# A change to a kernel

A Trainium2 kernel in raw Bass for eight cores. Each change is traced through the code before it is run; then its result is given, and at the end why.

## The inputs

From the reference program:

~~~python
D_MODEL = 1024
BATCH = 1
SEQ = 1024
DEPTH = 2
N_A_LAYERS = DEPTH // 2
N_B_LAYERS = DEPTH - N_A_LAYERS
HG_HEADS = 8
HG_DK = 128
HG_DV = D_MODEL // HG_HEADS
HG_KEY_WIDTH = HG_HEADS * HG_DK
HG_VAL_WIDTH = HG_HEADS * HG_DV
HG_CHUNK = 64
SWA_Q_HEADS = 16
SWA_KV_HEADS = 4
SWA_GROUP = SWA_Q_HEADS // SWA_KV_HEADS
SWA_HEAD_DIM = 64
SWA_WIDTH = SWA_Q_HEADS * SWA_HEAD_DIM
SWA_KV_WIDTH = SWA_KV_HEADS * SWA_HEAD_DIM
WINDOW = 128
SWA_BLOCK = WINDOW
MEM_TOKENS = 256
MEM_HEADS = 4
MEM_HEAD_DIM = 128
MEM_WIDTH = MEM_HEADS * MEM_HEAD_DIM
ROPE_THETA = 10000.0
NORM_EPS = 1e-6
A_IN_SPLITS = (HG_KEY_WIDTH, HG_KEY_WIDTH, HG_VAL_WIDTH, HG_VAL_WIDTH, MEM_WIDTH, MEM_WIDTH)
B_IN_SPLITS = (SWA_WIDTH, SWA_WIDTH, MEM_WIDTH, MEM_WIDTH)
A_IN_WIDTH = sum(A_IN_SPLITS)
B_IN_WIDTH = sum(B_IN_SPLITS)
A_OUT_WIDTH = HG_VAL_WIDTH + MEM_WIDTH
B_OUT_WIDTH = SWA_WIDTH + MEM_WIDTH
kernel_name = "yoco_hgrn2_swa_sink_memory_trunk"
_drawn_inputs = setup_inputs
def setup_inputs(seed: int = 0) -> dict:
    key = jax.random.key(seed)
    ks = jax.random.split(key, 20)
    def nrm(k, shape, scale):
        return jax.random.normal(k, shape, jnp.float32) * scale
    x = nrm(ks[0], (BATCH, SEQ, D_MODEL), 1.0)
    mem = nrm(ks[1], (BATCH, MEM_TOKENS, D_MODEL), 1.0)
    offsets = jax.random.randint(ks[2], (BATCH, 1), 0, 4096, dtype=jnp.int32)
    positions = offsets + jnp.arange(SEQ, dtype=jnp.int32)[None, :]
    return {
        "x": x,
        "mem": mem,
        "positions": positions,
        "pre_norm_g": 1.0 + nrm(ks[3], (DEPTH, D_MODEL), 0.02),
        "post_norm_g": 1.0 + nrm(ks[4], (DEPTH, D_MODEL), 0.02),
        "mem_norm_g": 1.0 + nrm(ks[5], (DEPTH, D_MODEL), 0.02),
        "w_mem_kv": nrm(ks[6], (DEPTH, D_MODEL, 2 * MEM_WIDTH), D_MODEL ** -0.5),
        "a_w_in": nrm(ks[7], (N_A_LAYERS, D_MODEL, A_IN_WIDTH), D_MODEL ** -0.5),
        "a_lb_logits": nrm(ks[8], (N_A_LAYERS + 1, HG_KEY_WIDTH), 0.5),
        "a_out_norm_g": 1.0 + nrm(ks[9], (N_A_LAYERS, HG_VAL_WIDTH), 0.02),
        "a_w_out": nrm(ks[10], (N_A_LAYERS, A_OUT_WIDTH, D_MODEL), A_OUT_WIDTH ** -0.5),
        "kv_norm_g": 1.0 + nrm(ks[11], (D_MODEL,), 0.02),
        "w_kv_shared": nrm(ks[12], (D_MODEL, 2 * SWA_KV_WIDTH), D_MODEL ** -0.5),
        "b_w_in": nrm(ks[13], (N_B_LAYERS, D_MODEL, B_IN_WIDTH), D_MODEL ** -0.5),
        "b_sinks": nrm(ks[14], (N_B_LAYERS, SWA_Q_HEADS), 0.5),
        "b_w_out": nrm(ks[15], (N_B_LAYERS, B_OUT_WIDTH, D_MODEL), B_OUT_WIDTH ** -0.5),
    }
def setup_inputs(seed=0):
    import zlib
    import numpy as np
    out = dict(_drawn_inputs(seed))
    spreads = {}
    factors = {'mem_norm_g': 7.435, 'a_out_norm_g': 10.677, 'kv_norm_g': 17.197, 'b_sinks': 48.527}
    for name, (base, spread) in spreads.items():
        noise = np.random.default_rng([zlib.crc32(name.encode()), seed]).standard_normal(out[name].shape)
        drawn = base * np.exp(spread * noise) if base else spread * noise
        out[name] = __import__('jax').numpy.asarray(drawn.astype(out[name].dtype))
    for name, factor in factors.items():
        out[name] = (out[name] * factor).astype(out[name].dtype)
    return out
~~~

## The kernel

This version passes the check below. Parts that the changes do not touch are left out, as marked.

~~~python
from contextlib import ExitStack
import numpy as np
import concourse.bass as bass
from concourse import mybir
F32 = mybir.dt.float32
F32R = mybir.dt.float32r
I32 = mybir.dt.int32
U8 = mybir.dt.uint8
ACT = mybir.ActivationFunctionType
ALU = mybir.AluOpType
AX = mybir.AxisListType
CORES = 8
P = 128
D = 1024
SEQ = 1024
KB = D // P
PAST = SEQ - 2 * P
TB = SEQ // P
PB = PAST // P
HALF = 512
HEADS = 8
LEVELS = 8
MT = 256
# ... lines 24 to 26 left out
DH = 64
# ... lines 28 to 37 left out
SEGMENTS = ((slice(0, 2), 0, HALF),)
BANKS = 4
TILE = 32
CHUNK_UNITS = 4
STAGES = (("f0", 1, 6, 4), ("q", 2, 2, 4), ("v0", 1, 8, 4), ("f1", 1, 8, 4), ("v1", 1, 8, 4), ("mq", 1, 2, 4),
          ("gm", 1, 2, 4), ("mk0", 1, 2, 4), ("mv0", 1, 2, 4), ("g", 2, 2, 4), ("out0", 2, 2, 6), ("mk1", 1, 2, 4),
          ("bq0", 1, 1, 4), ("kv", 1, 2, 4), ("bq1", 1, 1, 4), ("bmq", 1, 1, 4), ("mv1", 1, 2, 4), ("bg", 2, 1, 4), ("bgm", 1, 1, 4),
          ("out1", 2, 1, 6))
SOURCES = {"q": ("a_in", 0), "f0": ("a_in", 2), "f1": ("a_in", 3), "v0": ("a_in", 4), "v1": ("a_in", 5),
           "g": ("a_in", 6), "mq": ("a_in", 8), "gm": ("a_in", 9), "out0": ("a_out", 0), "mk0": ("mem_kv", 0),
           "mv0": ("mem_kv", 1), "mk1": ("mem_kv", 2), "mv1": ("mem_kv", 3), "kv": ("kv", 0), "bq0": ("b_in", 0),
           "bq1": ("b_in", 1),
           "bg": ("b_in", 2), "bmq": ("b_in", 4), "bgm": ("b_in", 5), "out1": ("b_out", 0)}
LATE = (0, 1, 2, 3, 8, 9, 10, 11, 4, 5, 6, 7)
LAST = ((0, 0, 4), (1, 0, 4), (0, 4, 8), (1, 4, 8), (0, 8, 12), (1, 8, 12))
def plan():
    job, unit, units = {}, {}, []
    j = 0
    for name, chunks, blocks, per in STAGES:
        job[name], unit[name] = j, len(units)
        j += chunks * blocks
        src, first = SOURCES[name]
# ... lines 60 to 62 left out
        for c in range(chunks):
            units += [(src, (first + c) * per + k // 2) for k in (LATE if name == "out0" else range(2 * per)) if k % 2 == 0]
# ... lines 65 to 74 left out
def build(nc, t):
    ctx = ExitStack()
    with ctx:
# ... lines 78 to 82 left out
        def at(name, kb, shape, dt=F32):
# ... lines 84 to 91 left out
        ident = keep("ident", [P, P])
# ... lines 93 to 113 left out
        rt = keep("rt", [P, TB])
# ... lines 115 to 143 left out
        R = at("R", A1, [P, SEQ])
# ... lines 145 to 171 left out
        MHI = at("MHI", A2, [P, KB, MT], F32R)
        MLO = at("MLO", A2 + 8, [P, KB, MT], F32R)
# ... lines 174 to 209 left out
        S = ctx.enter_context(nc.psum_tensor("S", [P, BANKS, HALF], F32))
        s_pre, s_first, s_const = sem("s_pre"), sem("s_first"), sem("s_const")
# ... lines 212 to 219 left out
        s_side = sem("s_side")
# ... lines 221 to 226 left out
        s_xhi, s_xlo, s_xsq, s_xacc, s_r, s_rt = (sem(n) for n in ("s_xhi", "s_xlo", "s_xsq", "s_xacc", "s_r", "s_rt"))
# ... lines 228 to 287 left out
        def f_bank(h, half):
            return side(("f2", half)) if h == 2 else bank(f_job(h, half))
        def f_read(ins, h, half):
            if h == 2:
                side_read(ins, ("f2", half))
# ... lines 293 to 300 left out
        def side(name):
            return S[:, side_use[name] % BANKS, :]
        def side_full(eng, name):
            eng.wait_ge(s_side, side_use[name] + 1)
        def side_read(ins, name):
            ins.then_inc(s_side_read[side_use[name] % BANKS], 1)
# ... lines 307 to 312 left out
        def _(pe):
            mm = nc.tensor.matmul
            n_used = [0]
            def begin(name):
                n = len(side_use)
                side_use[name] = n
                if n >= BANKS:
                    pe.wait_ge(s_side_read[n % BANKS], n // BANKS)
                return S[:, n % BANKS, :]
            def turn(name, blocks, wait):
                wait()
                out = begin(name)
                for i, b in enumerate(blocks):
                    ins = nc.tensor.transpose(out[:, i * P:(i + 1) * P], b, ident[:, :])
                ins.then_inc(s_side, 1)
# ... lines 328 to 331 left out
            def jobs(members, unit, last=True, order=range(KB), ready=None, between={}):
# ... lines 333 to 335 left out
                for n, k in enumerate(order):
# ... lines 337 to 342 left out
                    for j, hi, lo in members:
                        mm(bank(j), hi(k), wh, start=(n == 0), stop=False)
                        mm(bank(j), hi(k), wl, start=False, stop=False)
                        ins = mm(bank(j), lo(k), wh, start=False, stop=end)
# ... lines 347 to 352 left out
                    for work in between.get(n, ()):
                        work()
            def head_job(j, unit, col, last, between={}):
                for k in range(KB):
# ... lines 357 to 359 left out
                    for half in range(2):
                        if k == 0:
                            job_taken(pe, j + half - BANKS)
                        mm(bank(j + half), wh, xhi[half][:, k, :], start=(k == 0), stop=False)
                        mm(bank(j + half), wh, xlo[half][:, k, :], start=False, stop=False)
                        ins = mm(bank(j + half), wl, xhi[half][:, k, :], start=False, stop=(k == KB - 1))
                        if k == KB - 1:
                            ins.then_inc(s_job, 1)
                            if last:
                                unit_freed[u] = (s_job, j + 2)
                        elif last and half == 1 and k % 2 == 1:
                            release(u, ins)
                    for work in between.get(k, ()):
                        work()
            def x_of(parts, tb):
                half, c = tb // 4, tb % 4 * P
                return lambda k: parts[half][:, k, c:c + P]
            def win(tensor, w):
                return lambda k: tensor[:, k, w * P:(w + 1) * P]
            def sums():
                pe.wait_ge(s_set, 2)
                pe.wait_ge(s_xacc, 4)
                for half in range(2):
                    mm(side(("ss", half)), ones[:, :], SQ[:, 1, 0, half * HALF:(half + 1) * HALF], start=True, stop=True)\
# ... lines 384 to 391 stand in the diff
                mm(Z[:, 0, 0:P], ones[:, :], ones[:, :], start=True, stop=True)
            for name in (("ss", 0), ("ss", 1), ("f2", 0), ("f2", 1)):
                begin(name)
            w0 = [(w_hi[0][:, 0, h * P:(h + 1) * P], w_lo[0][:, 0, h * P:(h + 1) * P]) for h in range(3)]
            pe.wait_ge(s_w_hi_half, 1)
            for half, high, low in ((0, s_xhi_half, s_xlo_half), (1, s_xhi, s_xlo)):
                pe.wait_ge(high, 1)
                for h in range(3):
                    mm(f_bank(h, half), w0[h][0], xhi[half][:, 0, :], start=True, stop=False)
                pe.wait_ge(low, 1)
                for h in range(3):
                    mm(f_bank(h, half), w0[h][0], xlo[half][:, 0, :], start=False, stop=False)
                pe.wait_ge(s_w_lo_half, 1)
                for h in range(3):
                    mm(f_bank(h, half), w0[h][1], xhi[half][:, 0, :], start=False, stop=False)
            for k in range(1, KB):
                u = UNIT["f0"] + k // 2
                parts = [(h, half, slice(h * P, (h + 1) * P)) for h in range(3) for half in range(2)]
# ... lines 410 to 412 left out
                for h, half, c in parts:
                    mm(f_bank(h, half), wh[:, c], xhi[half][:, k, :], start=False, stop=False)
                pe.wait_ge(s_xlo, k + 1)
                for h, half, c in parts:
                    mm(f_bank(h, half), wh[:, c], xlo[half][:, k, :], start=False, stop=False)
# ... lines 418 to 420 left out
                for h, half, c in parts:
                    ins = mm(f_bank(h, half), wl[:, c], xhi[half][:, k, :], start=False, stop=(k == KB - 1))
                    if k == KB - 1:
                        ins.then_inc(s_side if h == 2 else s_job, 1)
            head_job(f_job(3, 0), UNIT["f0"], 3 * P, last=True, between={2: [rt_turn(0)], 4: [rt_turn(1)]})
            def q_job(ch, between):
                for i in range(2):
                    job_taken(pe, JOB["q"] + 2 * ch + i - BANKS)
                for part in range(2):
                    for k in range(KB):
# ... lines 431 to 433 left out
                        for i in range(2):
                            j = JOB["q"] + 2 * ch + i
                            out = bank(j)[:, part * 2 * P:(part + 1) * 2 * P]
                            c = (2 * i + part) * P
                            wh, wl = w_hi[slot(u)][:, k % 2, c:c + P], w_lo[slot(u)][:, k % 2, c:c + P]
                            mm(out, wh, xh, start=(k == 0), stop=False)
                            mm(out, wh, xl, start=False, stop=False)
                            ins = mm(out, wl, xh, start=False, stop=(k == KB - 1))
                            if part and k == KB - 1:
                                ins.then_inc(s_job, 1)
                        if part and k == KB - 1:
                            unit_freed[u] = (s_job, JOB["q"] + 2 * ch + 2)
                        elif part and k % 2:
                            release(u, ins)
                        for work in between.get(KB * part + k, ()):
                            work()
            def kd_turn(h):
                def work():
                    for part, tbs in enumerate((range(4), range(4, PB))):
# ... lines 453 to 463 stand in the diff
                def work():
                    pe.wait_ge(s_fk, 4 * b + 4)
                    pe.wait_ge(s_q, 2 * b + 2)
                    out = begin(("dg", b, w))
                    tiles(out, TILE, T[:, w, b, 0], T[:, 1 - w, b, 1]).then_inc(s_side, 1)
                return work
            def level(b, l):
                def work():
# ... lines 472 to 478 stand in the diff
                    job_taken(pe, JOB[f"v{b}"] + TB - 1)
                    pe.wait_ge(s_flip, 1)
                    out = begin(("vr", b))
                    mm(out, flip[:, :], VW[:, 1, b * HALF:(b + 1) * HALF], start=True, stop=True).then_inc(s_side, 1)
                return work
            def state(b):
                def work():
                    for tb in range(PB):
                        job_taken(pe, JOB[f"v{b}"] + tb)
                    side_taken(pe, *[("kd", 4 * b + i, part) for i in range(4) for part in range(2)])
                    out = begin(("st", b))
                    for i in range(4):
                        for tb in range(PB):
                            ins = mm(out[:, i * P:(i + 1) * P], KDT[:, i, tb, :], VP[:, tb, i * P:(i + 1) * P],
                                     start=(tb == 0), stop=(tb == PB - 1))
                    ins.then_inc(s_side, 1)
                return work
            def mix(b, w):
                def work():
                    for tb in range(PB, TB):
                        job_taken(pe, JOB[f"v{b}"] + tb)
                    side_taken(pe, ("lv", b, LEVELS - 2), ("lv", b, LEVELS - 1), ("st", b))
                    if w:
                        side_taken(pe, ("vr", b))
                    pe.wait_ge(s_qc, b + 1)
                    out = begin(("o", b, w))
                    for i in range(4):
                        h = 4 * b + i
                        o = out[:, i * P:(i + 1) * P]
                        mm(o, PT[:, i, w, :], VW[:, w, h * P:(h + 1) * P], start=True, stop=False)
                        if w == 1:
                            mm(o, PT2[:, i, :], VW[:, 0, h * P:(h + 1) * P], start=False, stop=False)
                        ins = mm(o, T[:, 1, b, 1 - w, i, :], ST[:, i, :], start=False, stop=True)
                    ins.then_inc(s_side, 1)
                return work
            q_job(0, {9: [kd_turn(0)]})
            q_job(1, {5: [kd_turn(1)], 13: [kd_turn(2)]})
# ... lines 516 to 532 stand in the diff
            def mq_turn(i):
                def work():
                    turn(("mq", i), [MQT0[:, w, (2 * i + h) * P:(2 * i + h + 1) * P] for h in range(2) for w in range(2)],
                         lambda: (job_taken(pe, JOB["mq"]), job_taken(pe, JOB["mq"] + 1)))
                return work
            def km_turn(layer, i):
                def work():
                    turn(("km", layer, i), [KMT[:, mb, (2 * i + h) * P:(2 * i + h + 1) * P]
                                            for h in range(2) for mb in range(2)],
                         lambda: (job_taken(pe, JOB[f"mk{layer}"]), job_taken(pe, JOB[f"mk{layer}"] + 1)))
                return work
            def mem_scores(w, i):
                def work():
                    side_taken(pe, ("km", w // 2, i), ("mqb",) if w == 2 else ("mq", i))
                    out = begin(("ms", w, i))
                    for a in range(2):
                        h = 2 * i + a
                        q = MQB[:, h, :] if w == 2 else MQ[:, h, w * P:(w + 1) * P]
                        ins = mm(out[:, a * MT:(a + 1) * MT], q, (KTB if w == 2 else KT)[:, h, :], start=True, stop=True)
                    ins.then_inc(s_side, 1)
                return work
            def mem_turn(w, i):
                def work():
                    p = PMB if w == 2 else PM[:, w]
                    turn(("mp", w, i), [p[:, 2 * i + a, k * P:(k + 1) * P] for a in range(2) for k in range(2)],
                         lambda: side_taken(pe, ("ms", w, i)))
                return work
            def mem_mix(w):
                def work():
# ... lines 562 to 564 left out
                    out = begin(("mo", w))
                    for h in range(MH):
                        for k in range(2):
                            p = PTMB[:, h, k, :] if w == 2 else PTM[:, w, h, k, :]
                            ins = mm(out[:, h * P:(h + 1) * P], p, VM[:, k, h * P:(h + 1) * P], start=(k == 0), stop=(k == 1))
                    ins.then_inc(s_side, 1)
                return work
            def o_turn(i):
                def work():
                    src = [O[:, w, (2 * i + k) * P:(2 * i + k + 1) * P] if i < 4 else
                           OM[:, w, (2 * (i - 4) + k) * P:(2 * (i - 4) + k + 1) * P] for k in range(2) for w in range(2)]
                    turn(("oT", i), src, lambda: side_taken(pe, ("mo", 0), ("mo", 1)) if i >= 4 else pe.wait_ge(s_gate, 2 + 2 * (i // 2)))
                return work
            def pair(name, lhs_hi, lhs_lo, between, ready=None, ch=0, units=4, order=range(KB)):
                jobs([(JOB[name] + 2 * ch + w, win(lhs_hi, w), win(lhs_lo, w)) for w in range(2)], UNIT[name] + units * ch,
                     between=between, ready=ready, order=order)
# ... lines 581 to 587 stand in the diff
                                   6: [mem_scores(1, 0)], 7: [mem_scores(1, 1)]})
            pair("g", *xw, {3: [mem_turn(0, 0)], 4: [mem_turn(0, 1)], 6: [mem_turn(1, 0)], 7: [mem_turn(1, 1)]})
            pair("g", *xw, {1: [mem_mix(0)], 2: [mem_mix(1)], 4: [o_turn(4)], 5: [o_turn(5)], 6: [o_turn(0)], 7: [o_turn(1)]}, ch=1)
            pair("out0", OHI, OLO, {6: [o_turn(2)], 7: [o_turn(3)]}, ready=lambda k: side_taken(pe, ("oT", k // 2)), units=6,
                 order=LATE)
            def h_turn(w, i):
                def work():
                    turn(("h", w, i), [HN[:, w, (4 * i + k) * P:(4 * i + k + 1) * P] for k in range(4)],
                         lambda: pe.wait_ge(s_hn, 2 - w))
                return work
            for w in (1, 0):
                jobs([(out0_job(w, 1), win(OHI, w), win(OLO, w))], UNIT["out0"] + 6, last=(w == 0), order=LATE,
                     between={} if w else {9: [h_turn(1, 0)], 10: [h_turn(1, 1)]})
            pair("mk1", MHI, MLO, {}, ready=lambda k: pe.wait_ge(s_mlo, KB + k + 1))
            def k_turn():
                turn(("k",), [KR[:, w, a * P:(a + 1) * P] for a in range(2) for w in range(2)], lambda: pe.wait_ge(s_kr, 2))
            def bq_turn(ch):
                def work():
                    turn(("bq", ch), [QR[:, ch, i].rearrange("p o d -> p (o d)") for i in range(4)],
                         lambda: pe.wait_ge(s_qr, ch + 1))
                return work
            def scores(ch, m):
                def work():
                    side_taken(pe, ("k",), ("bq", ch))
                    out = [begin(("sc", ch, m, o)) for o in range(2)]
                    for i in range(2):
                        for o in range(2):
                            rows = slice(o * DH, (o + 1) * DH)
                            ins = mm(out[o][:, i * 2 * P:(i + 1) * 2 * P], QT[rows, ch, 2 * m + i, :], KTS[rows, ch, :],
                                     start=True, stop=True)
                            if i:
                                ins.then_inc(s_side, 1)
                return work
            def p_turn(ch, i):
                def work():
                    turn(("sp", ch, i), [SM[ch][:, i, o, k * P:(k + 1) * P] for o in range(2) for k in range(2)],
                         lambda: pe.wait_ge(s_sexp, ch + 1))
                return work
            def swa_mix(ch):
                def work():
                    side_taken(pe, *[("sp", ch, i) for i in range(4)])
                    out = begin(("so", ch))
                    for k in range(2):
                        for o in range(2):
                            ins = mm(out[o * DH:(o + 1) * DH, :], KV[:, k, 2 * P + (2 * ch + o) * DH:2 * P + (2 * ch + o + 1) * DH],
                                     PTS[:, ch, :, o, k, :], start=(k == 0), stop=(k == 1))
                    ins.then_inc(s_side, 1)
                return work
            def mqb_turn():
                turn(("mqb",), [MQB0[:, h * P:(h + 1) * P] for h in range(MH)], lambda: job_taken(pe, JOB["bmq"]))
            def gb_turn(ch):
                def work():
                    turn(("gbT", ch), [GB[:, ch * HALF + i * P:ch * HALF + (i + 1) * P] for i in range(4)],
                         lambda: pe.wait_ge(s_gb, ch + 1))
                return work
            def om_turn():
                turn(("obT", 2), [OBT[:, D + k * P:D + (k + 1) * P] for k in range(4)], lambda: side_taken(pe, ("mo", 2)))
            def own(tensor):
                return lambda k: tensor[:, k, :]
            def single(name, ch, between, ready=None):
                jobs([(JOB[name] + ch, own(BHI), own(BLO))], UNIT[name] + 4 * ch, between=between, ready=ready)
            s_, p_ = scores, p_turn
# ... lines 650 to 657 stand in the diff
            for ch in range(2):
                job_taken(pe, JOB["out1"] + ch - BANKS)
            u = UNIT["out1"]
            for ch, lo, hi in LAST:
                out = bank(JOB["out1"] + ch)
                for k in range(lo, hi):
                    split(pe, u)
                    if k < 8:
                        pe.wait_ge(s_oblo, k // 4 + 1)
                    else:
                        side_taken(pe, ("obT", 2))
                    wh, wl = w_hi[slot(u)][:, k % 2, :], w_lo[slot(u)][:, k % 2, :]
                    mm(out, OBHI[:, k, :], wh, start=(k == 0), stop=False)
                    mm(out, OBHI[:, k, :], wl, start=False, stop=False)
                    ins = mm(out, OBLO[:, k, :], wh, start=False, stop=(k == OB - 1))
                    if k == OB - 1:
# ... lines 674 to 680 left out
        def _(sp):
            def load(u):
                slot_free(sp, u)
                src, i = UNITS[u]
                if gathered(u):
                    rows = i - i % 2
                    for o in range(2):
                        sp.dma_start(w_raw[slot(u)][o * DH:(o + 1) * DH, :, :],
                                     t[src][rows + o].rearrange("(j d) m n -> d j m n", j=2)[:, :, i % 2, :])\
# ... lines 690 to 706 left out
            for dst, src in ((lb2[:, :, :], "lb"), (ident[:, :], "ident")):
                sp.dma_start(dst, t[src]).then_inc(s_first, 16)
# ... lines 709 to 740 left out
        def _(act):
            A = nc.scalar.activation
            steps = Steps(act, s_act_step)
            def w_high(first, end):
                for u in range(first, end):
# ... lines 746 to 751 left out
            def token_rms(half):
                side_full(act, ("ss", half))
                r = R[:, half * HALF:(half + 1) * HALF]
                side_read(A(r, side(("ss", half)), ACT.Ln, scale=1.0 / D, bias=eps_c[:, :]), ("ss", half))
                side_taken(act, ("ss", half))
                A(r, r, ACT.Exp, scale=-0.5).then_inc(s_r, 1)
# ... lines 758 to 815 left out
            def kd_copy(h):
                if h == 4:
                    side_full(act, ("st", 0))
                for part, (lo, hi) in enumerate(((0, 4), (4, PB))):
                    side_full(act, ("kd", h, part))
                    side_read(A(KDT[:, h % 4, lo:hi, :], side(("kd", h, part))[:, 0:(hi - lo) * P], ACT.Copy), ("kd", h, part))
            def v_copy(b, tb):
# ... lines 823 to 829 left out
                job_read(A(dst, bank(j), ACT.Copy, scale=rt[:, tb:tb + 1]), j)
# ... lines 831 to 844 left out
            def turned_copy(b):
                side_full(act, ("vr", b))
                side_read(A(VW[:, 1, b * HALF:(b + 1) * HALF], side(("vr", b)), ACT.Copy), ("vr", b))
            def o_copy(b, w):
                side_full(act, ("o", b, w))
                s = side(("o", b, w))
# ... lines 851 to 946 left out
            def mq_copy(w):
                j = JOB["mq"] + w
                job_full(act, j)
                job_read(A(MQT0[:, w, :], bank(j), ACT.Copy, scale=rt[:, 6 + w:7 + w]), j)
# ... lines 951 to 956 left out
            def m_high(layer):
# ... lines 958 to 960 left out
                for k in range(KB):
                    A(MHI[:, k, :], MT0[:, k, :], ACT.Copy, scale=mem_col[:, layer, k:k + 1]).then_inc(s_mhi, 1)
# ... lines 963 to 970 left out
            def copy_side(dst, name):
                side_full(act, name)
                side_read(A(dst, side(name), ACT.Copy), name)
            def mem_exp(w, i):
                act.wait_ge(s_mmax, 2 * w + i + 1)
                p = PMB[:, :, :] if w == 2 else PM[:, w]
                for a in range(2):
                    h = 2 * i + a
                    ins = A(p[:, h, :], side(("ms", w, i))[:, a * MT:(a + 1) * MT], ACT.Exp, scale=MEM_SCALE,
                            bias=mmax[:, w, h:h + 1], accum_out=mden[:, w, h:h + 1])
                side_read(ins, ("ms", w, i))
# ... lines 982 to 992 left out
            def o_high(i):
                side_full(act, ("oT", i))
                s = side(("oT", i)).rearrange("p (k m) -> p k m", k=2)
# ... lines 996 to 1012 left out
            for i in range(2):
                copy_side(MQ[:, 2 * i:2 * i + 2, :], ("mq", i))
# ... lines 1015 to 1065 left out
            def h_high(w, i):
                side_full(act, ("h", w, i))
                s = side(("h", w, i))
# ... lines 1069 to 1095 left out
            def swa_exp(ch):
# ... lines 1097 to 1102 left out
                c = slice(8 * ch, 8 * ch + 8)
# ... lines 1104 to 1116 left out
            def om_high():
                side_full(act, ("obT", 2))
                A(OBHI[:, 8:OB, :], side(("obT", 2)), ACT.Copy).then_inc(s_ohi, 1)
# ... lines 1120 to 1129 left out
            copy_job(MQB0[:, :], JOB["bmq"])
# ... lines 1131 to 1135 left out
            mem_copy(VM, "mv1", 0)
            mem_copy(VM, "mv1", 1)
# ... lines 1138 to 1164 left out
        def _(dve):
# ... lines 1166 to 1168 left out
            COPY = nc.vector.tensor_copy
            steps = Steps(dve, s_dve_step)
            def w_low(first, end):
                for u in range(first, end):
                    dve.wait_ge(s_w_hi, u + 1)
                    TT(w_lo[slot(u)][:, :, :], w_raw[slot(u)][:, :, :], w_hi[slot(u)][:, :, :].bitcast(F32), ALU.subtract)\
                        .then_inc(s_w_lo, 1)
# ... lines 1176 to 1206 left out
            w_low(3, 4)
            x_low(7)
            square_sum(1, 2, 1)
            square_sum(1, 3, 2)
            dve.wait_ge(s_xacc, 3)
            TT(SQ[:, 1, 0, :], SQ[:, 1, 0, :], SQ[:, 1, 1, :], ALU.add).then_inc(s_xacc, 1)
            def bounds():
                dve.wait_ge(s_first, 16 * 2)
                steps.then(TT(lb[:, :], lb2[:, 0, :], lb2[:, 1, :], ALU.max))
                TT(lb2[:, :, :], lb2[:, :, :], bc(lb[:, :], 2), ALU.subtract).then_inc(s_lb_diff, 1)
            def bounds_end():
                dve.wait_ge(s_lb_exp, 1)
                steps.then(TT(lb[:, :], lbt[:, 0, :], lbt[:, 1, :], ALU.add))
                steps.then(nc.vector.reciprocal(lb[:, :], lb[:, :]))
                TT(oml[:, :], lb[:, :], lbt[:, 1, :], ALU.mult).then_inc(s_lb, 1)
                TT(lb[:, :], lb[:, :], lbt[:, 0, :], ALU.mult).then_inc(s_lb, 1)
# ... lines 1223 to 1229 stand in the diff
                job_full(dve, JOB["q"] + j)
                s = bank(JOB["q"] + j).rearrange("p (h w t) -> p h w t", h=2, w=2)
                h = slice(j % 2 * 2, j % 2 * 2 + 2)
                TT(T[:, 1, j // 2, 1, h, :], s[:, :, 0, :], bc(R[:, PAST:PAST + P], 2), ALU.mult)
                ins = TT(T[:, 0, j // 2, 1, h, ::-1], s[:, :, 1, :], bc(R[:, PAST + P:], 2), ALU.mult)
                job_read(ins, JOB["q"] + j)
            def q_gate(j):
                dve.wait_ge(s_qsig, j + 1)
                q = T[:, :, j // 2, 1, j % 2 * 2:j % 2 * 2 + 2, :]
                TT(q, q, QE[:, j, :].rearrange("p (x h t) -> p x h t", x=2, h=2), ALU.mult).then_inc(s_q, 1)
            def clamp(x, src, at_, signal):
                dve.wait_ge(src, at_)
                TS(x, x, BIG, None, ALU.min).then_inc(signal, 1)
            def f_scale(h):
                for half in range(2):
                    c = slice(half * HALF, (half + 1) * HALF)
                    dve.wait_ge(s_r, half + 1)
# ... lines 1247 to 1249 left out
                    f_read(TT(FE[h % 2][:, c], f_bank(h, half), R[:, c], ALU.mult), h, half)
            def f_first():
                for half in range(2):
                    f_full(dve, 0, half)
                    f_read(COPY(FE[0][:, half * HALF:(half + 1) * HALF], f_bank(0, half)), 0, half)
                for half in range(2):
                    c = slice(half * HALF, (half + 1) * HALF)
                    dve.wait_ge(s_r, half + 1)
                    job_taken(dve, f_job(0, half))
                    TT(FE[0][:, c], FE[0][:, c], R[:, c], ALU.mult).then_inc(s_f0, 1)
# ... lines 1260 to 1262 left out
            def f_keys(h):
# ... lines 1264 to 1267 left out
                w = [slice(PAST + i * P, PAST + (i + 1) * P) for i in range(2)]
# ... lines 1269 to 1282 left out
            def dif(b, l):
                half = 1 << l
                if l >= 3:
                    side_full(dve, ("lv", b, l - 3))
                if l == 0:
                    dve.wait_ge(s_fcum, 4 * b + 4)
                if half == P:
                    TT(E2[l % 3][:, 0], CW[:, 0], CW[:, 0, :, P - 1:P].to_broadcast([P, 4, P]), ALU.subtract).then_inc(s_dif, 1)
                    return
                n = 4 * P // (2 * half)
                c = CW[:, :, :, :].rearrange("p w h t -> p w (h t)").rearrange("p w (n f i) -> p w n f i", f=2, i=half)
                for f in range(2):
                    start, side_step = ((0, 4 * P), (4 * P + half, -4 * P))[f]
                    e = strided(E2[l % 3][:, 0, 0, :], start, (side_step, 2), (2 * half, n), (1, half))
                    ins = TT(e, c[:, :, :, f, :], c[:, :, :, 1, 0:1].to_broadcast([P, 2, n, half]), ALU.subtract)
                ins.then_inc(s_dif, 1)
# ... lines 1299 to 1302 left out
            def diag(b, w):
# ... lines 1304 to 1307 left out
                side_read(TT(pt, side(("dg", b, w)).rearrange("p (h t) -> p h t", h=4), bc(ident[:, :], 4), ALU.mult), ("dg", b, w))
            def merge(b, l):
# ... lines 1310 to 1312 left out
                if half == P:
                    ins = COPY(PT2[:, :, ::-1], side(name).rearrange("p (h t) -> p h t", h=4))
                else:
# ... lines 1316 to 1320 left out
                    s = side(name).rearrange("p (h n f i) -> p h n f i", h=4, f=2, i=half)
# ... lines 1322 to 1328 left out
                side_read(ins, name)
            def state_copy(b):
                side_full(dve, ("st", b))
                side_read(COPY(ST[:, :, :], side(("st", b)).rearrange("p (h t) -> p h t", h=4)), ("st", b))
            def o_sums(b, w):
                dve.wait_ge(s_osq, 2 * b + w + 1)
                side_read(nc.vector.tensor_reduce(oss[:, 2 * b + w, :], side(("o", b, w)).rearrange("p (h d) -> p h d", h=4),
                                                  AX.X, ALU.add), ("o", b, w))
            def rope_angles():
                ang, k = rope_c[:, :, :], rope_k[:, :, :]
                steps.then(COPY(pos[:, :], pos_i[:, :]))
# ... lines 1340 to 1343 left out
                steps.then(COPY(rope_i[:, :, :], k))
                steps.then(COPY(k, rope_i[:, :, :]))
# ... lines 1346 to 1363 left out
            for b in range(2):
# ... lines 1365 to 1369 left out
                if b == 0:
# ... lines 1371 to 1373 left out
                    COPY(flip[:, ::-1], ident[:, :]).then_inc(s_flip, 1)
                    for w in range(2):
                        steps.add(COPY(level_mask[:, w], level_f[w][:, :, :]))
# ... lines 1377 to 1409 left out
                    w_low(15, 16)
                    q_scale(2)
                    q_gate(0)
                    q_gate(1)
                else:
                    for h in range(4, HEADS):
                        f_keys(h)
                        f_sums(h)
                        if h == 6:
                            w_low(22, 24)
                        if h < 7:
                            f_scale(h + 1)
                            decay_keys(h)
                            clamp(FE[(h + 1) % 2][:, :], s_fe, h + 2, s_fclamp)
                dif(b, 0)
                if b == 0:
# ... lines 1426 to 1439 stand in the diff
                        clamp(QE[:, 2, :], s_qe, 3, s_qclamp)
                        clamp(QE[:, 3, :], s_qe, 4, s_qclamp)
                    if b == 0 and l == 3:
                        q_gate(2)
                        q_gate(3)
                w_low(18 + 8 * b, 20 + 8 * b)
                state_copy(b)
                if b == 0:
                    rope_angles()
                w_low(20 + 8 * b, 22 + 8 * b)
            def clamps(i):
                for w in range(2):
                    clamp(GE[:, w, :], s_ge, i + w + 1, s_gclamp)
            def m_gate(w):
                j = JOB["gm"] + w
                dve.wait_ge(s_gsig, w + 1)
                job_read(STT(G[:, w, :], bank(j), rt[:, 6 + w:7 + w], GE[:, w, :], ALU.mult, ALU.mult), j)
            def m_low(layer):
                for k in range(KB):
                    dve.wait_ge(s_mhi, KB * layer + k + 1)
                    STT(MLO[:, k, :], MT0[:, k, :], mem_col[:, layer, k:k + 1], MHI[:, k, :].bitcast(F32), ALU.mult,
                        ALU.subtract).then_inc(s_mlo, 1)
            def mem_max(w, i):
                side_full(dve, ("ms", w, i))
                c = slice(2 * i, 2 * i + 2)
                steps.then(nc.vector.tensor_reduce(mmax[:, w, c], side(("ms", w, i)).rearrange("p (a m) -> p a m", a=2),
# ... lines 1466 to 1470 left out
            def mem_gate(w):
                side_full(dve, ("mo", w))
                if w < 2:
                    dve.wait_ge(s_minv, w + 1)
                    for h in range(MH):
                        c = slice(h * P, (h + 1) * P)
                        ins = STT(OM[:, w, c], side(("mo", w))[:, c], minv[:, w, h:h + 1], G[:, w, c], ALU.mult, ALU.mult)
                    side_read(ins, ("mo", w))
# ... lines 1479 to 1481 left out
                for h in range(MH):
                    c = slice(h * P, (h + 1) * P)
                    g = slice(D + h * P, D + (h + 1) * P)
                    ins = STT(OBT[:, g], side(("mo", w))[:, c], minv[:, w, h:h + 1], GB[:, g], ALU.mult, ALU.mult)
                side_read(ins, ("mo", w))
            def o_gates(ch):
                clamps(2 + 2 * ch)
                c = slice(ch * HALF, (ch + 1) * HALF)
                dve.wait_ge(s_rn, 1)
                for w in range(2):
                    j = JOB["g"] + 2 * ch + w
                    dve.wait_ge(s_ge, 2 + 2 * ch + w + 1)
                    job_read(STT(O[:, w, c], bank(j), rt[:, 6 + w:7 + w], O[:, w, c], ALU.mult, ALU.mult), j)
                for w in range(2):
                    job_taken(dve, JOB["g"] + 2 * ch + w)
                    dve.wait_ge(s_gsig, 2 + 2 * ch + w + 1)
                    for h in range(4):
                        c = slice(ch * HALF + h * P, ch * HALF + (h + 1) * P)
                        ins = STT(O[:, w, c], O[:, w, c], rn[:, 2 * ch + w, h:h + 1], GE[:, w, h * P:(h + 1) * P], ALU.mult, ALU.mult)
                    ins.then_inc(s_gate, 1)
            def o_low(n, i):
                s = side(("oT", i)).rearrange("p (k m) -> p k m", k=2)
# ... lines 1504 to 1510 left out
                side_read(ins, ("oT", i))
# ... lines 1512 to 1514 left out
            def y_gain(w, ch):
# ... lines 1516 to 1518 left out
                c = slice(ch * HALF, (ch + 1) * HALF)
# ... lines 1520 to 1530 left out
            def h_low(w, i):
                s = side(("h", w, i))
# ... lines 1533 to 1542 left out
                side_read(ins, ("h", w, i))
# ... lines 1544 to 1623 left out
            def mask(ch, m, o):
                name = ("sc", ch, m, o)
                side_full(dve, name)
                side_read(TT(SM[ch][:, 2 * m:2 * m + 2, o, :], side(name).rearrange("p (i k) -> p i k", i=2), bc(window[:, :], 2), ALU.add), name)
            def maxima(ch):
                c = slice(8 * ch, 8 * ch + 8)
# ... lines 1630 to 1634 left out
            def denominators(ch):
                c = slice(8 * ch, 8 * ch + 8)
# ... lines 1637 to 1639 left out
            def gb_gate(n):
                j = JOB["bg"] + n if n < 2 else JOB["bgm"]
                dve.wait_ge(s_gsig, 7 + n)
                c = slice(n * HALF, (n + 1) * HALF)
# ... lines 1644 to 1651 left out
            def swa_gate(ch):
# ... lines 1653 to 1655 left out
                side_read(TT(g, side(("so", ch)), g, ALU.mult), ("so", ch))
# ... lines 1657 to 1678 left out
            def sp_move(i):
                name = ("sp", 0, i)
                side_full(dve, name)
                side_read(COPY(PTS[:, 0, i].rearrange("p o k t -> p (o k t)"), side(name)), name)
# ... lines 1683 to 1704 left out
            def om_low():
                dve.wait_ge(s_ohi, OB + 3)
                side_read(TT(OBLO[:, 8:OB, :], side(("obT", 2)).rearrange("p (k t) -> p k t", k=4),
# ... lines 1708 to 1720 left out
            for ch in range(2):
                c = slice(ch * HALF, (ch + 1) * HALF)
# ... lines 1723 to 1728 left out
            for ch in range(2):
                c = slice(ch * HALF, (ch + 1) * HALF)
# ... lines 1731 to 1733 left out
        def _(pool):
            GT = nc.gpsimd.tensor_tensor
            nc.gpsimd.memset(level_f[1][:, :, :], 0.0).then_inc(s_zero, 1)
            for b in range(2):
                pool.wait_ge(s_q, 2 * b + 2)
                for l in range(LEVELS):
# ... lines 1740 to 1744 left out
                    e, first, second = (a.rearrange("p (n f i) -> p n f i", f=2, i=half)
                                        for a in (flat(E2[l % 3][:, :, :, :]), early(b), late(b)))
                    GT(e[:, :, 0, :], e[:, :, 0, :], first[:, :, 0, :], ALU.mult)
# ... lines 1748 to 1753 left out
def constants():
# ... lines 1755 to 1757 left out
        half = 1 << l
# ... lines 1759 to 1761 left out
    return {"ident": np.eye(P, dtype=np.float32), "level": level, "freq": freq}
# ... lines 1763 to 1781 left out
def _own(i, core):
    x, positions = i["x"][0], i["positions"][0]
    at = np.concatenate([128 * (core - 1) - 1 - np.arange(PAST), 128 * (core - 1) + np.arange(2 * P)])
    rows = np.where((at >= 0)[:, None], x[np.maximum(at, 0)], np.zeros((1, 1), x.dtype))
    pos = np.where(at[PAST:] >= 0, positions[np.maximum(at[PAST:], 0)], np.zeros(1, positions.dtype))
    feat = rows.reshape(2, HALF, 4, 2, P).transpose(0, 2, 4, 3, 1)
    x = {f"x{g}": feat[half, :, :, :, first:first + n] for g, (half, first, n) in enumerate(SEGMENTS)}
    return {**x, "xt": rows[PAST:].reshape(2, P, D).transpose(1, 0, 2), "pos": pos.reshape(2, P).T,
# ... lines 1790 to 1803 left out
~~~

## The check

Each version is built for the chip and then run in the instruction-level simulator with its race detector on. The run must end, and the outputs must be finite and agree with the reference within bounds. A version can fail by a data race, a semaphore race, a deadlock, NaN or inf, wrong values, a read of memory that it has not written, or a refusal by the build. The simulator fills memory that was never written with NaN and refuses most reads of bytes that still belong to an earlier tile. The race detector takes semaphore waits and drains, with what follows from them, as order. Queue order serves between TensorE's matmuls and transposes, except in the row-tile case below; on another engine it does not order a compute instruction's write after an earlier compute instruction's read, whatever the distance. It also counts as data races, when nothing orders them, two engines on one PSUM bank and 32-partition quadrant, reads included; two matmuls from different row tiles of one tiling mode into one bank and quadrant; and two Pool instructions in which different Q7 cores both read or both write the same 16 partitions, the cores being counted from each operand's start partition. A wait on an engine's compute instruction covers its earlier compute instructions. Most reads of SBUF or PSUM bytes last written under another tensor's name are refused, padding included.

## Change 1, to the kernel above

~~~diff
--- before.py
+++ after.py
@@ -384,8 +384,13 @@
                         .then_inc(s_side, 1)
             def rt_turn(half):
                 def work():
-                    turn(("rt", half), [R[:, half * HALF + c:half * HALF + c + P] for c in range(0, HALF, P)],
-                         lambda: (pe.wait_ge(s_r, half + 1), pe.wait_ge(s_first, 16 * 2)))
+                    pe.wait_ge(s_r, half + 1)
+                    pe.wait_ge(s_first, 16 * 2)
+                    out = begin(("rt", half))
+                    for i in range(4):
+                        rows, c = slice(i * TILE, (i + 1) * TILE), half * HALF + i * P
+                        ins = mm(out[:, i:i + 1], R[rows, c:c + P], ident[rows, i * TILE:i * TILE + 1], start=True, stop=True)
+                    ins.then_inc(s_side, 1)
                 return work
             pe.wait_ge(s_set, 1)
             for _ in range(WARM):
@@ -453,11 +458,11 @@
                         turn(("kd", h, part), [KP[h % 2][:, tb * P:(tb + 1) * P] for tb in tbs],
                              lambda: pe.wait_ge(s_kd, h + 1))
                 return work
-            def tiles(out, size, keys, queries):
+            def tiles(out, size, keys, queries, across=0):
                 for i in range(4):
                     for first in range(0, P, size):
-                        part = slice(first, first + size)
-                        ins = mm(out[part, i * P + first:i * P + first + size], keys[:, i, part], queries[:, i, part],
+                        part, other = slice(first, first + size), slice(first ^ across, (first ^ across) + size)
+                        ins = mm(out[part, i * P + other.start:i * P + other.stop], keys[:, i, part], queries[:, i, other],
                                  start=True, stop=True)
                 return ins
             def diagonal(b, w):
@@ -472,7 +477,9 @@
                     e = E2[l % 3]
                     pe.wait_ge(s_hat, LEVELS * b + l + 1)
                     out = begin(("lv", b, l))
-                    tiles(out, min(P, max(TILE, 2 << l)), e[:, 0], e[:, 1]).then_inc(s_side, 1)
+                    half = 1 << l
+                    across = half if TILE <= half < P else 0
+                    tiles(out, max(TILE, half), e[:, 0], e[:, 1], across).then_inc(s_side, 1)
                 return work
             def turned_values(b):
                 def work():
@@ -516,17 +523,17 @@
             for b in range(2):
                 f, v = f"f{b}", f"v{b}"
                 for i in range(4 * b):
-                    between = ({1: [turned_values(0)], 2: [mix(0, 0)], 5: [mix(0, 1)]}, {}, {2: [kd_turn(4)]}, {3: [kd_turn(5)]})[i]
+                    between = ({1: [turned_values(0)], 3: [mix(0, 0)], 5: [mix(0, 1)]}, {}, {2: [kd_turn(4)]}, {3: [kd_turn(5)]})[i]
                     head_job(f_job(4 + i, 0), UNIT[f], i * P, last=(i == 3), between=between)
                 diagonals, levels = [diagonal(b, 0), diagonal(b, 1)], [[level(b, l)] for l in range(LEVELS)]
                 steps = ({4: [kd_turn(6)]},
-                         {0: diagonals, 3: [kd_turn(7)], 6: levels[0]},
-                         {0: levels[1], 3: levels[2], 5: levels[3], 7: levels[4]},
-                         {2: levels[5], 4: levels[6], 6: levels[7], 7: [state(1)]}) if b else (
+                         {3: [kd_turn(7)], 6: diagonals + levels[0]},
+                         {3: levels[1] + levels[2]},
+                         {0: levels[3] + levels[4], 5: levels[5] + levels[6], 7: levels[7] + [state(1)]}) if b else (
                          {},
-                         {0: diagonals, 3: levels[0], 4: [kd_turn(3)], 6: levels[1]},
-                         {1: levels[2], 4: levels[3], 7: levels[4]},
-                         {2: levels[5], 5: levels[6], 7: levels[7] + [state(0)]})
+                         {3: diagonals + levels[0], 4: [kd_turn(3)]},
+                         {1: levels[1] + levels[2], 7: levels[3] + levels[4]},
+                         {5: levels[5] + levels[6], 7: levels[7] + [state(0)]})
                 for g in range(4):
                     jobs([(JOB[v] + tb, x_of(xhi, tb), x_of(xlo, tb)) for tb in (2 * g, 2 * g + 1)], UNIT[v], last=(g == 3),
                          between=steps[g])
@@ -581,7 +588,7 @@
             def window_x(parts):
                 return parts[1][:, :, 2 * P:]
             xw = window_x(xhi), window_x(xlo)
-            pair("mq", *xw, {0: [turned_values(1)], 1: [mix(1, 0)], 4: [mix(1, 1)]})
+            pair("mq", *xw, {0: [turned_values(1)], 3: [mix(1, 0)], 6: [mix(1, 1)]})
             pair("gm", *xw, {4: [mq_turn(0)], 5: [mq_turn(1)]})
             pair("mk0", MHI, MLO, {}, ready=lambda k: pe.wait_ge(s_mlo, k + 1))
             pair("mv0", MHI, MLO, {2: [km_turn(0, 0), km_turn(0, 1)], 4: [mem_scores(0, 0)], 5: [mem_scores(0, 1)],
@@ -650,8 +657,8 @@
             single("bq0", 0, {1: [h_turn(0, 0)], 2: [h_turn(0, 1)]}, ready=lambda k: pe.wait_ge(s_blo, k + 1))
             pair("kv", KHI, KLO, {}, ready=lambda k: side_taken(pe, ("h", 1, k // 4), ("h", 0, k // 4)))
             single("bq1", 0, {1: [bq_turn(0)], 3: [km_turn(1, 0)], 4: [km_turn(1, 1)], 7: [k_turn]})
-            single("bmq", 0, {2: [s_(0, 0)], 5: [s_(0, 1)], 7: [bq_turn(1)]})
-            pair("mv1", MHI, MLO, {0: [mqb_turn], 1: [s_(1, 0)], 3: [s_(1, 1)], 5: [p_(0, 0)], 6: [p_(0, 1)], 7: [mem_scores(2, 0)]})
+            single("bmq", 0, {3: [s_(0, 0), s_(0, 1)], 7: [bq_turn(1)]})
+            pair("mv1", MHI, MLO, {0: [mqb_turn], 3: [s_(1, 0), s_(1, 1)], 5: [p_(0, 0)], 6: [p_(0, 1)], 7: [mem_scores(2, 0)]})
             single("bg", 0, {0: [p_(0, 2)], 1: [p_(0, 3)], 2: [mem_scores(2, 1)], 4: [p_(1, 0)], 5: [p_(1, 1)], 6: [p_(1, 2)], 7: [p_(1, 3)]})
             single("bg", 1, {1: [mem_turn(2, 0)], 3: [mem_turn(2, 1)], 6: [swa_mix(0)]})
             single("bgm", 0, {0: [gb_turn(0)], 1: [swa_mix(1)], 3: [mem_mix(2)], 6: [gb_turn(1)]})
@@ -1223,7 +1230,7 @@
             def token_scale(half):
                 side_full(dve, ("rt", half))
                 c = slice(4 * half, 4 * half + 4)
-                side_read(COPY(rt[:, c], side(("rt", half))[:, 0:HALF:P]), ("rt", half))
+                side_read(COPY(rt[:, c], side(("rt", half))[:, 0:4]), ("rt", half))
                 side_taken(dve, ("rt", half))
                 TS(nrt[:, c], rt[:, c], -1.0, None, ALU.mult).then_inc(s_rt, 1)
             def q_scale(j):
@@ -1426,14 +1433,15 @@
                     q_scale(3)
                 decay_keys(4 * b + 3)
                 dif(b, 1)
+                dif(b, 2)
                 diag(b, 0)
                 diag(b, 1)
-                dif(b, 2)
-                w_low(16 + 8 * b, 18 + 8 * b)
                 for l in range(LEVELS):
                     merge(b, l)
                     if l + 3 < LEVELS:
                         dif(b, l + 3)
+                    if l == 0:
+                        w_low(16 + 8 * b, 18 + 8 * b)
                     if l == 5:
                         carry(b)
                     if b == 0 and l == 1:
~~~

### Trace

1. The hunks in order.
 - `rt_turn`: four transposes become four matmuls on 32-row slices of `R` and `ident`, into columns 0..3 of one side bank; `s_side` still rises once.
 - `tiles`: gains `across`, so the output columns and query slice are shifted by XOR.
 - `level`: tile size becomes `max(TILE, half)`, with `across = half` for l = 5 and 6.
 - `between` for f1: `mix(0, 0)` moves from 2 to 3. `steps`: diagonals and levels are grouped and placed later.
 - `pair("mq", ...)`: mixes move from 1 and 4 to 3 and 6.
 - `bmq` and `mv1`: score calls are grouped in pairs.
 - `token_scale`: reads columns `0:4` in place of `0:HALF:P`.
 - DVE loop: `dif(b, 2)` moves ahead of the diags, and `w_low(16 + 8 * b, ...)` moves behind `merge(b, 0)`.

2. Values in `rt_turn`. `sums` multiplies by `ones[:, :]`, and `token_rms` works on the result, so every partition of `R` holds the same token row. For half 0, i = 0 the stationary operand is `R[0:32, 0:128]` and the moving one `ident[0:32, 0:1]`, which has its 1 at row 0. `out[m, 0] = R[0, m]`. For i = 3, `R[96:128, 384:512]` with `ident[96:128, 96:97]` gives `out[m, 3] = R[96, 384 + m]`. For half 1, i = 3, c = 896 and the slice ends at 1024, in bounds. `token_scale` reads `[:, 0:4]`, exactly the written columns. Values and readers match.

3. Waits in `rt_turn`. `pe.wait_ge(s_r, half + 1)` and `pe.wait_ge(s_first, 16 * 2)` are kept from the lambda; `begin(("rt", half))` keeps the slot wait. `rt` gets side numbers 4 and 5 (after `ss` 0, 1 and `f2` 0, 1), hence banks 0 and 1, each once `s_side_read` of that bank is 1. Operands are F32 in SBUF, output 4-byte in PSUM; legal. Each matmul has `start=True`: the Trainium skill's PSUM page says that clears bits and not data, so column 0 survives the starts for columns 1..3.

4. Are the four matmuls ordered among themselves? Contraction rows are `rows = slice(i * TILE, (i + 1) * TILE)` with `TILE = 32`: partitions 0:32, 32:64, 64:96, 96:128. The row tile follows the operands' start partition, so these are row tiles 0, 32, 64 and 96. M is 128 in each, so the mode is the same (32 rows by 128 columns), and each output `out[:, i:i+1]` covers all four quadrants of one 2 KiB bank.

 - i = 0: row tile 0, bank 0, quadrants 0..3.
 - i = 1: row tile 32, bank 0, quadrants 0..3.
 - i = 3: row tile 96, bank 0, quadrants 0..3.

 Between them there is no wait; only the last carries `then_inc(s_side, 1)`. The Trainium skill's PSUM page says that two TensorE writes from different row tiles of one tiling mode into one bank and quadrant collide, with silently wrong sums possible for 1 or 2 columns. The check also withholds queue order across row tiles. Disjoint columns do not help, since the conflict is by bank and quadrant. Half 1 repeats this in bank 1. This is an unordered pair on every schedule.

5. Does `scores` show that such row tiles are tolerated? It uses `rows = slice(o * DH, (o + 1) * DH)`, two row tiles, but writes `out[o]`, and `out` holds two separate `begin` banks. Within one bank all matmuls share a row tile. The new `rt_turn` lacks that separation.

6. `tiles` with `across`. Contraction is over all 128 partitions; `part` selects stationary columns and output partitions, so these are column tiles only. l = 0..4: size 32, across 0. l = 5: size 32, across 32: first = 0 writes `out[0:32, 32:64]`, first = 96 writes `out[96:128, 64:96]`. l = 6: size 64, across 64: first = 0 writes `out[0:64, 64:128]`, first = 64 writes `out[64:128, 0:64]`. l = 7: size 128, across 0. These cover the key/query pairs on opposite sides of each half. Whether `merge` touches the unwritten same-side blocks lies in omitted lines.

7. Do the regrouped side jobs deadlock? In b = 0 the order is dg0, dg1, lv0, kd3 part 0, kd3 part 1, lv1, lv2, lv3, lv4, and so on. lv1 reuses the bank of dg1, read by `diag(b, 1)` before any merge. lv2 needs `dif(b, 2)`, which now precedes the diags. lv3 needs `dif(b, 3)`, which follows `merge(b, 0)`, and lv0 was issued long before. lv4 reuses the bank of kd3 part 1 (n − 4), read by ACT, and its `dif(b, 4)` follows merge 1. lv5 and lv6 need merges 2 and 3, whose outputs PE has already issued. No cycle appears.

8. `w_low` behind `merge(b, 0)`. Unit counts: f0 0..3, q 4..11, v0 12..15, f1 16..19, v1 20..23, mq 24..27. For b = 0, units 16 and 17 are f1, while lv0 is issued inside v0. For b = 1, units 24 and 25 are mq, while lv0 is in v1. PE needs neither low part before lv0, so it closes.

9. Moved `dif(b, 2)` writes `E2[2]`. For b = 1 the last level to use it was l = 5 of b = 0, whose `lv` DVE awaited in the earlier merge. Among the levels, safe from the printed order.

10. Grouped scores: `s_(0, 0), s_(0, 1)` take four consecutive side numbers, so four distinct banks, and both row tiles stay apart. Masks consume by name and the names keep their order. The moved mixes keep their own waits and come before the same successors.

11. Weighing: schedule, ring and value checks give no certain fault. The `rt_turn` matmuls meet the row-tile bank rule with nothing between them, early in the run and on every schedule. The forecast is a data race report on the PSUM bank of `("rt", 0)`.

Verdict before the run: it fails with a data race (chance of passing: 4 in 100).

### Result

The version failed with a data race.

~~~text
PsumBankConflict: PSUM bank conflict (core 0): PE WRITE(S) and the earlier PE WRITE(S) both use PSUM bank 4, partitions 0-31, and nothing orders them: the earlier instruction is PE instruction #189 and engine PE is only synchronized with PE instructions through #166. PSUM collision: two Tensor Engine matmuls from different row tiles (stationary operands at SBUF partitions 0 and 32, tiling mode 32x128) write the same PSUM bank quadrant (partitions 0-127 and 0-127) without ordering. The PE array runs different row tiles of one tiling mode concurrently; on trn2 this is NRT error 1004 (PSUM_COLLISION) at 4 or more fp32 columns per matmul and silently wrong sums at 1-2 columns.
Prior Instruction I-424 :  PE Matmult wait:S[s_side_read0]>=1 out=[dt.float32@S_set:[[2048, 128], [1, 1]]] in=[dt.float32@ident_49_set:[[128, 32], [1, 1]], dt.float32@R_115_set:[[1024, 32], [1, 128]]] start_tensor_calc=True stop_tensor_calc=True tile_size=(32, 128) tile_position=(0, 0) 
Current Instruction I-425 :  PE Matmult out=[dt.float32@S_set+1:[[2048, 128], [1, 1]]] in=[dt.float32@ident_49_set+4128:[[128, 32], [1, 1]], dt.float32@R_115_set+32896:[[1024, 32], [1, 128]]] start_tensor_calc=True stop_tensor_calc=True tile_size=(32, 128) tile_position=(32, 0) 
~~~

## Trying a fix

Step 4 found it: I-424 and I-425 are i = 0 and i = 1 of `rt_turn(0)`, tile positions (0, 0) and (32, 0), writing columns 0 and 1 of one bank of `S`, reported as bank 4. `R` repeats across partitions, so rows 0:32 serve all four.

~~~diff
--- before.py
+++ after.py
@@ -389,6 +389,6 @@
                     out = begin(("rt", half))
                     for i in range(4):
-                        rows, c = slice(i * TILE, (i + 1) * TILE), half * HALF + i * P
-                        ins = mm(out[:, i:i + 1], R[rows, c:c + P], ident[rows, i * TILE:i * TILE + 1], start=True, stop=True)
+                        c = half * HALF + i * P
+                        ins = mm(out[:, i:i + 1], R[0:TILE, c:c + P], ident[0:TILE, 0:1], start=True, stop=True)
                     ins.then_inc(s_side, 1)
                 return work
~~~

All eight matmuls now use row tile 0, so queue order serves inside each bank and the last `s_side` increment covers the group. `ident[0:TILE, 0:1]` selects row 0 of `R`, giving the same scales in columns 0 to 3. `scores` still separates its row tiles by bank. The remaining risk is a hidden fault in the regrouped levels or in what `merge` reads at l = 5 and 6; the printed order shows none, so a pass is likely. Chance of passing: 87 in 100.

The patched version passed the check.

The run confirms that the patched version passes in the simulator; it was not run on a chip. The patch cures the fault: both halves of `rt_turn` now keep one row tile per bank. It gives up only the spread of the four matmuls over four row tiles, and keeps the narrow outputs and the `0:4` read. The regrouped levels and scores passed along with it, but no run tested one of those hunks alone.

## Why change 1 failed

The deciding rule is in the message and in the Trainium skill's PSUM page: TensorE writes from different row tiles of one tiling mode may not meet in one bank and quadrant unordered. Separate columns do not separate them. Before the change, `turn(...)` transposed full 128-partition slices of `R`, so queue order was enough.

A chip would be harmed: at one fp32 column per matmul the page and the message give silently wrong sums, which would corrupt `rt`.

The trace in hindsight. The forecast of a data race was right, and step 4 decided it. Step 3's ring count holds too: `rt` half 0 is side number 4, index 0 in `S`, which agrees with the wait in the message. The message's bank 4 is the physical bank, step 4's bank 0 the index in `S`.

Step 9 leaned on `merge`, whose wait is left out; printed lines give the same order, since `state_copy(0)` waits for `("st", 0)`, which PE issues after level 7. Step 6 left the same-side blocks open because the lines of `merge` that read them are left out.

The patched version keeps the `across` tiles, regrouped levels and scores, and moved `w_low`, so nothing that steps 6 to 10 weighed failed in the simulator.

To carry over. When a full-partition transpose is replaced by matmuls on 32-row slices, list each matmul's operand start partition, output bank and output quadrants: two different row tiles of one mode that write one bank and quadrant need an order between them, even for single, disjoint columns; otherwise their outputs must be kept apart by bank or by quadrant.
